# A change to a kernel

A Trainium2 kernel in Tile. Each change is traced through the code before it is run; then its result is given, and at the end why.

## The inputs

From the reference program:

~~~python
D_MODEL = 1024
BATCH = 1
SEQ = 1024
DEPTH = 2
CTX_LEN = 256
GRID_W = 64
NA_HEADS = 4
NA_HEAD_DIM = 64
NA_WIN_ROWS = 8
NA_WIN_COLS = 16
NA_QBLOCK_COLS = 16
NA_KBLOCK_COLS = 32
MLA_HEADS = 4
MLA_NOPE_DIM = 64
MLA_ROPE_DIM = 32
MLA_V_DIM = 64
MLA_Q_RANK = 256
MLA_KV_RANK = 128
MLA_QBLOCK = 128
CM_GROUPS = 4
CM_GROUP_DIM = 64
CM_CHUNK = 128
SC_WIDTH = 256
SC_TAPS = 3
NA_WIDTH = NA_HEADS * NA_HEAD_DIM
MLA_WIDTH = MLA_HEADS * MLA_V_DIM
CM_WIDTH = CM_GROUPS * CM_GROUP_DIM
D_MIX = NA_WIDTH + MLA_WIDTH + CM_WIDTH + SC_WIDTH
IN_SIZES = (NA_WIDTH, NA_WIDTH, NA_WIDTH, NA_WIDTH,
            MLA_Q_RANK, MLA_KV_RANK, MLA_ROPE_DIM, MLA_WIDTH,
            CM_WIDTH, CM_WIDTH, CM_WIDTH,
            SC_WIDTH, SC_WIDTH, SC_WIDTH, SC_WIDTH)
D_IN = sum(IN_SIZES)
IN_SPLIT_POINTS = tuple(int(s) for s in np.cumsum(IN_SIZES)[:-1])
ROPE_BASE = 10000.0
NORM_EPS = 1e-6
NEG_INF = -1e9
kernel_name = "hybrid_headgroup_diffusion_block"
def setup_inputs(seed: int = 0) -> dict:
    key = jax.random.key(seed)
    ks = jax.random.split(key, 24)
    f32 = jnp.float32
    def nrm(k, shape, scale):
        return jax.random.normal(k, shape, f32) * scale
    return {
        "x": nrm(ks[0], (BATCH, SEQ, D_MODEL), 1.0),
        "c": nrm(ks[1], (BATCH, D_MODEL), 1.0),
        "ctx": nrm(ks[2], (BATCH, CTX_LEN, D_MODEL), 1.0),
        "c_ctx": nrm(ks[3], (D_MODEL,), 1.0),
        "norm_g": 1.0 + nrm(ks[4], (DEPTH, D_MODEL), 0.02),
        "w_mod": nrm(ks[5], (DEPTH, D_MODEL, 3 * D_MODEL), 0.5 * D_MODEL ** -0.5),
        "b_mod": nrm(ks[6], (DEPTH, 3 * D_MODEL), 0.01),
        "w_in": nrm(ks[7], (DEPTH, D_MODEL, D_IN), D_MODEL ** -0.5),
        "na_rpb": nrm(ks[8], (DEPTH, NA_HEADS, 2 * NA_WIN_ROWS - 1, 2 * NA_WIN_COLS - 1), 0.1),
        "mla_qn_g": 1.0 + nrm(ks[9], (DEPTH, MLA_Q_RANK), 0.02),
        "mla_w_uq": nrm(ks[10], (DEPTH, MLA_Q_RANK, MLA_HEADS * (MLA_NOPE_DIM + MLA_ROPE_DIM)), MLA_Q_RANK ** -0.5),
        "mla_kvn_g": 1.0 + nrm(ks[11], (DEPTH, MLA_KV_RANK), 0.02),
        "mla_w_ukv": nrm(ks[12], (DEPTH, MLA_KV_RANK, MLA_HEADS * (MLA_NOPE_DIM + MLA_V_DIM)), MLA_KV_RANK ** -0.5),
        "cm_ln_g": 1.0 + nrm(ks[13], (DEPTH, CM_WIDTH), 0.02),
        "cm_w_s": nrm(ks[14], (DEPTH, CM_GROUPS, CM_CHUNK, CM_CHUNK), CM_CHUNK ** -0.5),
        "cm_b_s": 1.0 + nrm(ks[15], (DEPTH, CM_GROUPS, CM_CHUNK), 0.02),
        "sc_w": nrm(ks[16], (DEPTH, SC_TAPS, SC_WIDTH), SC_TAPS ** -0.5),
        "w_out": nrm(ks[17], (DEPTH, D_MIX, D_MODEL), D_MIX ** -0.5),
        "final_g": 1.0 + nrm(ks[18], (D_MODEL,), 0.02),
    }
def setup_inputs(seed=0):
    import zlib
    import numpy as np
    out = dict(_drawn_inputs(seed))
    spreads = {}
    factors = {'ctx': 4.721,
     'norm_g': 6.786,
     'b_mod': 5.656,
     'na_rpb': 64.0,
     'mla_qn_g': 45.49,
     'mla_w_uq': 4.696,
     'mla_kvn_g': 49.529,
     'cm_ln_g': 64.0,
     'cm_b_s': 64.0,
     'final_g': 8.28}
    for name, (base, spread) in spreads.items():
        noise = np.random.default_rng([zlib.crc32(name.encode()), seed]).standard_normal(out[name].shape)
        drawn = base * np.exp(spread * noise) if base else spread * noise
        out[name] = jnp.asarray(drawn.astype(out[name].dtype))
    for name, factor in factors.items():
        out[name] = (out[name] * factor).astype(out[name].dtype)
    return out
~~~

## The kernel

This version passes the check below. Parts that the changes do not touch are left out, as marked.

~~~python
from contextlib import ExitStack
import numpy as np
import concourse.bass as bass
import concourse.tile as tile
from concourse import mybir
from concourse.masks import make_identity
from concourse._compat import with_exitstack
F32 = mybir.dt.float32
F32R = mybir.dt.float32r
AF = mybir.ActivationFunctionType
ALU = mybir.AluOpType
AX = mybir.AxisListType
PSUM = bass.MemoryType.PSUM
DRAM = bass.MemoryType.DRAM
D = 1024
SEQ = 1024
CTX = 256
TOK = SEQ + CTX
DEPTH = 2
# ... lines 20 to 22 left out
KC = D // 128
CHUNKS = ((0, 512), (512, 512), (1024, 256))
# ... lines 25 to 31 left out
BLOCKS = ("cu0", "cu1", "cg0", "cg1", "dc0", "dh0", "db0", "dg0", "dc1", "dh1", "db1", "dg1",
          "ckv0", "cq0", "cq1", "ak0", "ak1", "aq0", "aq1", "bg0", "bg1", "ag0", "ag1")
KCS = (0, 8, 24, 32)
CLS = (0, 1, 1, 2)
V_NG, V_BM, V_QN, V_KV, V_LN, V_SC, V_FG = 0, 8, 32, 34, 35, 37, 43
# ... lines 37 to 51 left out
def _bias_index():
    out = np.empty((2, 3, 128, 384), np.int64)
    for half in range(2):
        for cls, cb in enumerate((0, 1, 3)):
# ... lines 56 to 61 left out
            kc = KCS[cb] + j
            rs = np.clip(r - 4, 0, 8)
# ... lines 64 to 71 left out
def backbone(ctx: ExitStack, tc: tile.TileContext, a, yT, dbg=None):
    nc = tc.nc
    pe, act, dve, pool, sp = nc.tensor, nc.scalar, nc.vector, nc.gpsimd, nc.sync
    dbg = dbg or {}
    const = ctx.enter_context(tc.tile_pool(name="const", bufs=1))
    sb = ctx.enter_context(tc.tile_pool(name="sb", bufs=1))
    ps = ctx.enter_context(tc.tile_pool(name="ps", bufs=1, space=PSUM))
    dr = ctx.enter_context(tc.tile_pool(name="dr", bufs=1, space=DRAM))
    uid = [0]
    BUFS = {"x": 20, "g": 24, "wr": 2, "wh": 2, "wl": 2, "st": 2, "tmp": 6, "pt": 3, "v1": 4, "s": 24}
    SIZE = {"x": 512, "g": 1024, "wr": 1024, "wh": 1152, "wl": 1152, "st": 1024, "tmp": 512, "pt": 512,
            "v1": 256, "s": 40}
    def T(tag, shape, dt=F32):
        uid[0] += 1
        n = int(np.prod(shape))
        assert n <= SIZE[tag], (tag, shape)
        t = sb.tile([128, SIZE[tag]], dt, tag=tag, name=f"{tag}{uid[0]}", bufs=BUFS[tag])
        v = t[:, :n]
        if len(shape) == 2:
            v = v.rearrange("p (a b) -> p a b", a=shape[0])
        elif len(shape) == 3:
            v = v.rearrange("p (a b c) -> p a b c", a=shape[0], b=shape[1])
        return v
    def PS(tag, shape):
        uid[0] += 1
        n = int(np.prod(shape))
        t = ps.tile([128, 512], F32, tag=tag, name=f"ps{tag}{uid[0]}", bufs={"b": 5, "t": 2, "v": 1}[tag])
        v = t[:, :n]
        if len(shape) == 2:
            v = v.rearrange("p (a b) -> p a b", a=shape[0])
        elif len(shape) == 3:
            v = v.rearrange("p (a b c) -> p a b c", a=shape[0], b=shape[1])
        return v
    def C(name, shape, dt=F32, bufs=1):
        uid[0] += 1
        return const.tile([128] + list(shape), dt, tag=name, name=f"{name}_{uid[0]}", bufs=bufs)
    def after(inst, prev):
        if prev is not None:
            tc.add_manual_dep(inst.ins, prev.ins.name,
                              mybir.DependencyInfo(mybir.DependencyClass.NoSync, mybir.DependencyReason.DATA),
                              reason="one accumulation group at a time in a bank")
        return inst
    def f(ap):
        return ap.bitcast(F32)
    def mm3(out, ops, prev=None):
        n = 3 * len(ops)
        i = 0
        last = None
        for lh, ll, rh, rl in ops:
            for l_, r_ in ((lh, rh), (lh, rl), (ll, rh)):
                m = pe.matmul(out, l_, r_, start=(i == 0), stop=(i == n - 1))
                if i == 0:
                    after(m, prev)
                last = m
                i += 1
        return last
    ident = C("ident", [128])
# ... lines 129 to 150 left out
    def bcast_rows(r, n):
        pb = PS("t", [n * 128])
        for i in range(n):
            pe.transpose(pb[:, i * 128:(i + 1) * 128], r[:, i:i + 1].to_broadcast([128, 128]), ident)
        return pb
    x = {}
    def xap(kc, c):
# ... lines 158 to 170 stand in the diff
            act.activation(acc[:, :n], xa, AF.Square)
        else:
            sq = T("tmp", [512])
            act.activation(sq[:, :n], xa, AF.Square)
            dve.tensor_tensor(acc[:, :n], acc[:, :n], sq[:, :n], ALU.add)
    def stats_finish(acc, n):
        nt = n // 128
        pss = PS("t", [nt, 2])
        for i in range(nt):
            pe.matmul(pss[:, i, :], acc[:, i * 128:(i + 1) * 128], ones, start=True, stop=True)
        v = T("s", [nt])
        dve.tensor_scalar(v, pss[:, :, 0], 1.0 / D, EPS, ALU.mult, ALU.add)
        pb = bcast_rows(rstd_of(v, nt), nt)
        bc = T("tmp", [512])
        act.copy(bc[:, :n], pb)
        return bc[:, :n]
    mod = {}
    vecs = {}
    def layer_vecs(l):
# ... lines 190 to 199 stand in the diff
                          start=(hf == 0), stop=(hf == 1))
        rows = T("v1", [256])
        act.copy(rows, pr)
        pc = PS("t", [2, 2])
        for i in range(2):
            pe.matmul(pc[:, i, :], rows[:, i * 128:(i + 1) * 128], sel, start=True, stop=True)
        m, v = mod[l], vecs[l]
        if gi < 8:
# ... lines 208 to 211 left out
        else:
            for i in range(2):
                fb = 2 * (gi - 8) + i
                dve.tensor_scalar(m["G"][:, fb, :], pc[:, i, :], v[:, V_BM + 16 + fb:V_BM + 17 + fb], None, ALU.add)
    def split(hi, lo, raw, hi_eng="act", lo_eng="pool"):
# ... lines 217 to 221 left out
    def w_block(src, scale=None, **k):
        raw = T("wr", [1024])
        sp.dma_start(raw, src)
        hi, lo = T("wh", [1024], F32R), T("wl", [1024], F32R)
        if scale is None:
            split(hi, lo, raw, **k)
        else:
            act.activation(hi, raw, AF.Copy, scale=scale)
            dve.scalar_tensor_tensor(lo, raw, scale, f(hi), ALU.mult, ALU.subtract)
        return hi.rearrange("p (k n) -> p k n", k=8), lo.rearrange("p (k n) -> p k n", k=8)
# ... lines 232 to 241 left out
    def make_h(l, c, bc, H):
        n = CHUNKS[c][1]
        cond = 0 if c < 2 else 1
        m = mod[l]
        for kc in range(KC):
            h_one(m, c, kc, cond, n, bc, H)
    def h_one(m, c, kc, cond, n, bc, H):
        if c < 2:
            H[c, kc] = T("g", [2, 512], F32R)
            hi, lo = H[c, kc][:, 0, :], H[c, kc][:, 1, :]
        else:
            if kc % 2 == 0:
                H[c, kc] = T("g", [2, 2, 256], F32R)
            t = H[c, kc - kc % 2]
            hi, lo = t[:, kc % 2, 0, :], t[:, kc % 2, 1, :]
        xa = xap(kc, c)
        tmp = T("tmp", [512])[:, :n]
# ... lines 259 to 264 stand in the diff
        def hap(c, kc, hl):
            if c < 2:
                return H[c, kc][:, hl, :]
            return H[c, kc - kc % 2][:, kc % 2, hl, :]
        def htok(t, kc, hl):
            c, o = (t // 4, (t % 4) * 128) if t < 8 else (2, (t - 8) * 128)
            return hap(c, kc, hl)[:, o:o + 128]
        wsT = C("wsT", [4, 128])
        sp.dma_start(wsT, a["wsT"][l])
        bs = C("bs", [2, 128])
        sp.dma_start(bs, a["bs"][l])
        scr = {k: dr.tile(s, F32, name=f"scr_{k}{l}", tag=f"scr_{k}{l}") for k, s in
               (("cq", [2, 256, TOK]), ("ck", [2, 128, TOK]), ("kr", [2, 64, TOK]), ("k", [2, 256, TOK]),
                ("q", [2, 256, TOK]), ("v", [TOK, 256]))}
        M = {}
        def map_(fc, c):
            if c < 2:
                if (fc, c) not in M:
                    M[fc, c] = T("x", [512])
                return M[fc, c]
            if (fc // 2, 2) not in M:
                M[fc // 2, 2] = T("x", [2, 256])
            return M[fc // 2, 2][:, fc % 2, :]
        all_chunks = (0, 1, 2) if not last else (0, 1)
        def proj(name, chunks, evac, scale=None):
            hi, lo = w_block(a["wtb"][l, BLOCKS.index(name)], scale)
            for c in chunks:
# ... lines 292 to 297 stand in the diff
            act.activation(sg, p, AF.Silu)
            m = map_(fc, c)
            pool.tensor_tensor(m, m, sg, ALU.mult)
# ... lines 301 to 309 stand in the diff
                mm3(p, [(htok(t, kc, 0), htok(t, kc, 1), wcv(kc, 0), wcv(kc, 1)) for kc in range(KC)])
                gv = T("v1", [4, 64])
                act.activation(gv, p.rearrange("p (g n) -> p g n", g=4), AF.Gelu)
                st6 = T("s", [4, 6])
                mv = T("s", [4, 2])
                for g in range(4):
                    dve.bn_stats(st6[:, g, :], gv[:, g, :])
                for g in range(4):
                    dve.bn_aggr(mv[:, g, :], st6[:, g, :])
# ... lines 319 to 339 stand in the diff
            proj(f"dc{j}", all_chunks, lambda c, p: act.copy(map_(fc, c), p))
            zl = T("g", [1024])
            zc = None if last else T("tmp", [256])
            def conv_in(c, p):
                z = zl[:, c * 512:(c + 1) * 512] if c < 2 else zc
                dve.tensor_tensor(z, p, map_(fc, c), ALU.mult)
            proj(f"dh{j}", all_chunks, conv_in)
            for c in all_chunks:
# ... lines 348 to 381 left out
        rq = C("rq", [2, 10], bufs=2)
        cqs = C("cqs", [2, 10])
        def cq_evac(c, p, j):
            o, n = CHUNKS[c]
            nt = n // 128
            sq = T("tmp", [512])[:, :n]
            act.activation(sq, p, AF.Square)
            st = T("st", [2, 512], F32R)[:, :, :n]
# ... lines 390 to 396 left out
        for j in range(2):
            proj(f"cq{j}", all_chunks, lambda c, p: cq_evac(c, p, j))
        nq = 8 if last else 10
        ve = T("s", [10])[:, :nq]
        dve.tensor_tensor(ve, cqs[:, 0, :nq], cqs[:, 1, :nq], ALU.add)
        dve.tensor_scalar(ve, ve, 1.0 / 256, EPS, ALU.mult, ALU.add)
        r = rstd_of(ve, nq)
        sm = float(np.float32(96) ** np.float32(-0.5))
        dve.tensor_scalar(rq[:, 0, :nq], r, sm, None, ALU.mult)
        dve.tensor_scalar(rq[:, 1, :nq], r, -sm, None, ALU.mult)
        wav = w_tok(a["wav"][l], 288)
        KR = T("tmp", [10, 32])
        for t in range(10):
            p = PS("b", [288])
            mm3(p, [(htok(t, kc, 0), htok(t, kc, 1), wav(kc, 0), wav(kc, 1)) for kc in range(KC)])
            sv = T("v1", [256])
            act.copy(sv, p[:, :256])
            spill(scr["v"][t * 128:(t + 1) * 128, :], sv)
            dve.tensor_copy(KR[:, t, :], p[:, 256:288])
        KRd = T("g", [8, 128])
        KRc = T("tmp", [2, 128])
        krt = T("tmp", [2, 8, 32])
# ... lines 419 to 422 left out
        for hh in range(2):
# ... lines 424 to 427 left out
        for c in range(3):
            o, n = CHUNKS[c]
            nt = n // 128
# ... lines 431 to 465 left out
        uqh, uql = T("wh", [2, 512], F32R), T("wl", [2, 512], F32R)
# ... lines 467 to 481 left out
        cq = {}
# ... lines 483 to 493 left out
        V = []
        for c in range(3):
            nt = CHUNKS[c][1] // 128
            vt = T("g", [nt, 256])
            for i in range(0, nt, 2):
                p = PS("b", [2, 256])
                prev = None
                for k in range(2):
                    s_ = slice((i + k) * 128, (i + k + 1) * 128)
                    prev = mm3(p[:, k, :], [(ck[c][:, 0, s_], ck[c][:, 1, s_], ukh[:, 256:], ukl[:, 256:])], prev)
                act.copy(vt[:, i:i + 2, :], p)
            V += [vt[:, i, :] for i in range(nt)]
# ... lines 506 to 512 stand in the diff
        def normalise(rs, nq_, m_view, pv, ncol, shape3=None):
            k = rs.shape[-1]
            ssum = T("s", [nq_, 2, 1])
            dve.tensor_reduce(ssum, rs, AX.X, ALU.add)
            rc = T("s", [nq_, 2, 1])
            dve.reciprocal(rc, ssum)
            pb = PS("t", [nq_ * 128])
            for q in range(nq_):
                rb = T("v1", [2, 64])
                dve.tensor_copy(rb, rc[:, q].to_broadcast([128, 2, 64]))
                pe.transpose(pb[:, q * 128:(q + 1) * 128], rb.rearrange("p h n -> p (h n)"), ident)
            g = T("tmp", [nq_ * 128])
            gv = g if shape3 is None else g.rearrange(shape3[0], **shape3[1])
            pbv = pb if shape3 is None else pb.rearrange(shape3[0], **shape3[1])
# ... lines 527 to 612 stand in the diff
            for hl in range(2):
                pool.dma_start(t[hl * 64:hl * 64 + 64], scr["k"][hl, h * 64:h * 64 + 64, 0:1024])
            ks_.append(t)
        kc_ = T("g", [4, 256], F32R)
        for hl in range(2):
            pool.dma_start(kc_[hl * 64:hl * 64 + 64],
                           scr["k"][hl, :, 1024:1280].rearrange("(h p) n -> p h n", p=64))
        vl = []
        for rg in range(4):
            t = T("g", [4, 256])
            for cb in range(4):
                src = scr["v"][rg * 256:(rg + 1) * 256, :].rearrange("(r c) n -> r c n", c=64)
# ... lines 625 to 627 left out
        vc_ = T("g", [2, 256])
        sp.dma_start(vc_, scr["v"][1024:1280, :].rearrange("(t p) n -> p t n", p=128))
        def na_ctx(pair):
            qd = T("st", [2, 2, 256], F32R)
# ... lines 632 to 638 left out
            for t in range(2):
                s_ = PS("b", [2, 256])
                prev = None
                for h in range(2):
                    for hl in range(2):
# ... lines 644 to 647 left out
                        prev = m
                nb = T("s", [2])
                dve.reduce_max(nb, s_, AX.X, negate=True)
                pc = T("tmp", [2, 256])
                for h in range(2):
                    act.activation(pc[:, h, :], s_[:, h, :], AF.Exp, bias=nb[:, h:h + 1],
                                   accum_out=rs[:, t, h, :])
                Pm[t] = pc
            pv = PS("v", [256])
            for kk in range(2):
                pt_ = PS("t", [2, 256])
# ... lines 659 to 661 left out
                PT = T("pt", [2, 256])
                evac(PT, pt_)
                for h in range(2):
                    hh = 2 * pair + h
                    pe.matmul(pv[h * 64:h * 64 + 64, :], vc_[:, kk, hh * 64:hh * 64 + 64], PT[:, h, :],
                              start=(kk == 0), stop=(kk == 1))
            normalise(rs, 2, map_(pair, 2), pv, 256)
# ... lines 669 to 744 stand in the diff
            for fc in range(8):
                if c < 2:
                    t = T("g", [2, 512], F32R)
                else:
                    if fc % 2 == 0:
                        tt = T("g", [2, 2, 256], F32R)
                    t = tt[:, fc % 2]
                m = map_(fc, c)
                act.copy(t[:, 0, :], m)
# ... lines 754 to 805 stand in the diff
    sp.dma_start(tab, a["tab"])
# ... lines 807 to 830 stand in the diff
    ca = np.ascontiguousarray
    f32 = np.float32
    o = {}
    o["xT"] = ca(i["x"][0].T)
    o["ctxT"] = ca(i["ctx"][0].T)
# ... lines 836 to 850 left out
    for gi in range(8):
        for s in range(2):
            g[:, gi, :, :, :, s, :] = wm[:, :, :, :, s, gi, :].transpose(0, 1, 3, 2, 4)
    for gi in range(8, 12):
# ... lines 855 to 878 left out
    bs = np.repeat(i["cm_b_s"].reshape(DEPTH, 2, 2, 1, 128), 64, axis=3)
# ... lines 880 to 890 left out
    yT = nc.dram_tensor("yT", (D, SEQ), F32, kind="ExternalOutput").ap()
# ... lines 892 to 901 left out
~~~

## The check

Each version is built for the chip and then run in the instruction-level simulator with its race detector on. The run must end, and the outputs must be finite and agree with the reference within bounds. A version can fail by a data race, a semaphore race, a deadlock, NaN or inf, wrong values, a read of memory that it has not written, or a refusal by the build. The simulator fills memory that was never written with NaN and refuses most reads of bytes that still belong to an earlier tile. Tile gives a tile its slot at its first write; tiles of one tag take their slots in the order in which the code first writes them, while other ready work may be reordered; a deadlock over slots is found when the kernel is built. The race detector takes semaphore waits and drains, with what follows from them, as order. Queue order serves between TensorE's matmuls and transposes, except in the row-tile case below; on another engine it does not order a compute instruction's write after an earlier compute instruction's read, whatever the distance. It also counts as data races, when nothing orders them, two engines on one PSUM bank and 32-partition quadrant, reads included; two matmuls from different row tiles of one tiling mode into one bank and quadrant; and two Pool instructions in which different Q7 cores both read or both write the same 16 partitions, the cores being counted from each operand's start partition. A wait on an engine's compute instruction covers its earlier compute instructions. Most reads of SBUF or PSUM bytes last written under another tensor's name are refused, padding included.

## Change 1, to the kernel above

~~~diff
--- before.py
+++ after.py
@@ -158,13 +158,15 @@
         if c < 2:
             return x[kc, c]
         return x[kc // 2, 2][:, kc % 2, :]
-    for c in range(2):
-        for kc in range(KC):
-            x[kc, c] = T("x", [512])
-            sp.dma_start(x[kc, c], a["xT"][kc * 128:(kc + 1) * 128, c * 512:(c + 1) * 512])
-    for kp in range(4):
-        x[kp, 2] = T("x", [2, 256])
-        sp.dma_start(x[kp, 2], a["ctxT"][kp * 256:(kp + 1) * 256, :].rearrange("(k p) n -> p k n", p=128))
+    def load_x(c):
+        if c < 2:
+            for kc in range(KC):
+                x[kc, c] = T("x", [512])
+                sp.dma_start(x[kc, c], a["xT"][kc * 128:(kc + 1) * 128, c * 512:(c + 1) * 512])
+        else:
+            for kp in range(4):
+                x[kp, 2] = T("x", [2, 256])
+                sp.dma_start(x[kp, 2], a["ctxT"][kp * 256:(kp + 1) * 256, :].rearrange("(k p) n -> p k n", p=128))
     def sumsq_add(acc, kc, xa):
         n = xa.shape[-1]
         if kc == 0:
@@ -190,10 +192,10 @@
         vecs[l] = C("vecs", [NV], bufs=2)
         sp.dma_start(vecs[l], a["vecs"][l])
         mod[l] = {k: C("mod" + k, [8, 2], bufs=2) for k in "ABG"}
-    def mod_group(l, gi):
+    def mod_group(l, gi, tag="wr"):
         pr = PS("t", [256])
         for hf in range(2):
-            w = T("wr", [4, 256])
+            w = T(tag, [4, 256])
             sp.dma_start(w, a["wmod"][l, gi, hf].rearrange("p (k n) -> p k n", k=4))
             for k in range(4):
                 pe.matmul(pr[32 * k:32 * k + 32, :], sc[:, hf * 4 + k, :], w[:, k, :],
@@ -259,6 +261,7 @@
         dve.scalar_tensor_tensor(tmp, xa, m["A"][:, kc, cond:cond + 1], bc, ALU.mult, ALU.mult)
         act.activation(hi, tmp, AF.Identity, bias=m["B"][:, kc, cond:cond + 1])
         dve.scalar_tensor_tensor(lo, tmp, m["B"][:, kc, cond:cond + 1], f(hi), ALU.add, ALU.subtract)
+    fillers = []
     def layer(l, H):
         last = l == DEPTH - 1
         v = vecs[l]
@@ -292,6 +295,8 @@
                 p = PS("b", [CHUNKS[c][1]])
                 mm3(p, [(hi[:, kc, :], lo[:, kc, :], hap(c, kc, 0), hap(c, kc, 1)) for kc in range(KC)])
                 evac(c, p)
+            if fillers:
+                fillers.pop(0)()
         def gate(c, p, fc):
             n = CHUNKS[c][1]
             sg = T("tmp", [512])[:, :n]
@@ -301,9 +306,10 @@
         for j in range(2):
             proj(f"cu{j}", all_chunks, lambda c, p: act.activation(map_(4 + j, c), p, AF.Gelu))
         wcv = w_tok(a["wcv"][l], 256)
-        for c in all_chunks:
+        vns = {}
+        def cv_tokens(c):
             nt = CHUNKS[c][1] // 128
-            sgp = [PS("b", [nt, 128]) for _ in range(2)]
+            vns[c] = T("g", [nt, 4, 64])
             for i in range(nt):
                 t = c * 4 + i
                 p = PS("b", [256])
@@ -319,21 +325,31 @@
                 ve = T("s", [4])
                 dve.tensor_scalar(ve, mv[:, :, 1], EPS, None, ALU.add)
                 r = rstd_of(ve, 4)
-                vn = T("v1", [4, 64])
                 for g in range(4):
-                    dve.tensor_scalar(vn[:, g, :], gv[:, g, :], mv[:, g, 0:1], r[:, g:g + 1],
+                    dve.tensor_scalar(vns[c][:, i, g, :], gv[:, g, :], mv[:, g, 0:1], r[:, g:g + 1],
                                       ALU.subtract, ALU.mult)
-                for g in range(4):
-                    pe.matmul(sgp[g // 2][(g % 2) * 64:(g % 2) * 64 + 64, i, :], vn[:, g, :], wsT[:, g, :],
-                              start=True, stop=True)
+        def cv_gate(c):
+            nt = CHUNKS[c][1] // 128
             for j in range(2):
+                sgp = PS("b", [nt, 128])
+                for i in range(nt):
+                    for g in (2 * j, 2 * j + 1):
+                        pe.matmul(sgp[(g % 2) * 64:(g % 2) * 64 + 64, i, :], vns[c][:, i, g, :], wsT[:, g, :],
+                                  start=True, stop=True)
                 t2 = T("tmp", [nt, 128])
-                dve.scalar_tensor_tensor(t2, sgp[j], v[:, V_LN + j:V_LN + j + 1],
+                dve.scalar_tensor_tensor(t2, sgp, v[:, V_LN + j:V_LN + j + 1],
                                          bs[:, j, :].unsqueeze(1).to_broadcast([128, nt, 128]), ALU.mult, ALU.add)
                 m = map_(4 + j, c).rearrange("p (t n) -> p t n", n=128)
                 pool.tensor_tensor(m, m, t2, ALU.mult)
+        for c in all_chunks:
+            cv_tokens(c)
+            if c > 0:
+                cv_gate(c - 1)
+        cv_tail = [lambda: cv_gate(all_chunks[-1])]
         for j in range(2):
             proj(f"cg{j}", all_chunks, lambda c, p: gate(c, p, 4 + j))
+            while cv_tail:
+                cv_tail.pop()()
         for j in range(2):
             fc = 6 + j
             w = [v[:, V_SC + 3 * j + i:V_SC + 3 * j + i + 1] for i in range(3)]
@@ -506,7 +522,7 @@
         ev = [0]
         def evac(dst, src):
             ev[0] += 1
-            if ev[0] % 3 == 0:
+            if ev[0] % 2 == 0:
                 dve.tensor_copy(dst, src)
             else:
                 act.copy(dst, src)
@@ -527,86 +543,117 @@
             pvv = pv if shape3 is None else pv.rearrange(shape3[0], **shape3[1])
             dve.tensor_tensor(gv, pbv, m_view, ALU.mult)
             dve.tensor_tensor(m_view, pvv, gv, ALU.mult)
-        def mla_unit(pair, K, q0, cidx, keys):
-            o = q0 - CHUNKS[cidx][0]
-            p = PS("b", [2, 256])
-            prev = None
-            for h in range(2):
-                s_ = slice((2 * pair + h) * 128, (2 * pair + h + 1) * 128)
-                prev = mm3(p[:, h, :], [(uqh[:, k, s_], uql[:, k, s_], cq[cidx, k][:, 0, o:o + 256],
-                                         cq[cidx, k][:, 1, o:o + 256]) for k in range(2)], prev)
-            qt = T("tmp", [2, 256])
-            if cidx < 2:
-                dve.tensor_tensor(qt, p, tab[:, q0:q0 + 256].unsqueeze(1).to_broadcast([128, 2, 256]), ALU.mult)
-            else:
-                dve.tensor_scalar(qt, p, tabc, None, ALU.mult)
-            Q = T("st", [2, 2, 256], F32R)
-            act.copy(Q[:, 0], qt)
-            pool.tensor_tensor(Q[:, 1], qt, f(Q[:, 0]), ALU.subtract)
-            nk = sum(CHUNKS[c][1] for c in keys) // 128
-            rs = T("s", [2, 2, len(keys)])
-            Pm = {}
-            for h in range(2):
-                for t in range(2):
-                    tq = q0 // 128 + t
-                    qs = slice(t * 128, t * 128 + 128)
-                    mx = T("s", [len(keys)])
-                    sps = []
-                    for i, c in enumerate(keys):
-                        s_ = PS("b", [CHUNKS[c][1]])
-                        mm3(s_, [(Q[:, 0, h, qs], Q[:, 1, h, qs], K[h, c][:, 0, :], K[h, c][:, 1, :])])
-                        dve.reduce_max(mx[:, i:i + 1], s_, AX.X)
-                        sps.append(s_)
-                    nb = T("s", [2])
-                    if len(keys) > 1:
-                        dve.reduce_max(nb[:, 0:1], mx, AX.X)
-                    else:
-                        nb[:, 0:1]
-                    src = nb[:, 0:1] if len(keys) > 1 else mx[:, 0:1]
-                    dve.tensor_tensor(nb[:, 1:2], src, rq[:, 1, tq:tq + 1], ALU.mult)
-                    pl = T("g", [1024]) if len(keys) > 1 else None
-                    pc = T("v1", [256])
-                    for i, c in enumerate(keys):
-                        dst = pl[:, c * 512:(c + 1) * 512] if c < 2 else pc
-                        act.activation(dst, sps[i], AF.Exp, bias=nb[:, 1:2], scale=rq[:, 0, tq:tq + 1],
-                                       accum_out=rs[:, t, h, i:i + 1])
-                    for kk in range(8):
-                        if pl is not None:
-                            Pm[h, t, kk] = pl[:, kk * 128:(kk + 1) * 128]
-                    for kk in range(2):
-                        Pm[h, t, 8 + kk] = pc[:, kk * 128:(kk + 1) * 128]
-            pv = PS("v", [256])
-            ks = [kk for kk in range(10) if (0, 0, kk) in Pm]
-            for n_, kk in enumerate(ks):
-                pt_ = PS("t", [2, 256])
-                for h in range(2):
-                    for t in range(2):
-                        pe.transpose(pt_[:, h, t * 128:(t + 1) * 128], Pm[h, t, kk], ident)
-                PT = T("pt", [2, 256])
-                evac(PT, pt_)
-                for h in range(2):
-                    hh = 2 * pair + h
-                    pe.matmul(pv[h * 64:h * 64 + 64, :], V[kk][:, hh * 64:hh * 64 + 64], PT[:, h, :],
-                              start=(n_ == 0), stop=(n_ == len(ks) - 1))
-            normalise(rs, 2, map_(2 + pair, cidx)[:, o:o + 256], pv, 256)
-        for pair in range(2):
-            K = {}
+        Ks = {}
+        def mla_keys(pair):
+            K = Ks[pair] = {}
+            kctx = T("g", [2, 2, 256], F32R)
             for c in (2, 0, 1):
                 o, n = CHUNKS[c]
                 p = PS("b", [n])
                 s_ = slice(pair * 128, pair * 128 + 128)
                 mm3(p, [(ukh[:, s_], ukl[:, s_], ck[c][:, 0, :], ck[c][:, 1, :])])
                 for h in range(2):
-                    t = T("g", [2, n], F32R)
+                    t = T("g", [2, n], F32R) if c < 2 else kctx[:, h]
                     K[h, c] = t
                     hs = slice(h * 64, h * 64 + 64)
                     act.copy(t[0:64, 0, :], p[hs])
                     dve.tensor_tensor(t[0:64, 1, :], p[hs], f(t[0:64, 0, :]), ALU.subtract)
                     pool.dma_start(t[64:128], scr["kr"][:, :, o:o + n].rearrange("h p n -> p h n"))
+        class Mla:
+            def __init__(self, pair, q0, cidx, keys):
+                self.pair, self.q0, self.cidx, self.keys = pair, q0, cidx, keys
+                self.o = q0 - CHUNKS[cidx][0]
+                self.ks = list(range(10)) if len(keys) > 1 else [8, 9]
+                self.P, self.pts = {}, {}
+            def prep(self):
+                if self.pair not in Ks:
+                    mla_keys(self.pair)
+                pair, q0, cidx, o = self.pair, self.q0, self.cidx, self.o
+                p = PS("b", [2, 256])
+                prev = None
+                for h in range(2):
+                    s_ = slice((2 * pair + h) * 128, (2 * pair + h + 1) * 128)
+                    prev = mm3(p[:, h, :], [(uqh[:, k, s_], uql[:, k, s_], cq[cidx, k][:, 0, o:o + 256],
+                                             cq[cidx, k][:, 1, o:o + 256]) for k in range(2)], prev)
+                qt = T("tmp", [2, 256])
+                if cidx < 2:
+                    dve.tensor_tensor(qt, p, tab[:, q0:q0 + 256].unsqueeze(1).to_broadcast([128, 2, 256]), ALU.mult)
+                else:
+                    dve.tensor_scalar(qt, p, tabc, None, ALU.mult)
+                self.Q = T("st", [2, 2, 256], F32R)
+                act.copy(self.Q[:, 0], qt)
+                dve.tensor_tensor(self.Q[:, 1], qt, f(self.Q[:, 0]), ALU.subtract)
+                self.rs = T("s", [2, 2, len(self.keys)])
+            def scores(self, h, t):
+                keys, K, Q = self.keys, Ks[self.pair], self.Q
+                tq = self.q0 // 128 + t
+                qs = slice(t * 128, t * 128 + 128)
+                mx = T("s", [len(keys)])
+                sps = []
+                for i, c in enumerate(keys):
+                    s_ = PS("b", [CHUNKS[c][1]])
+                    mm3(s_, [(Q[:, 0, h, qs], Q[:, 1, h, qs], K[h, c][:, 0, :], K[h, c][:, 1, :])])
+                    dve.reduce_max(mx[:, i:i + 1], s_, AX.X)
+                    sps.append(s_)
+                nb = T("s", [2])
+                src = mx[:, 0:1]
+                if len(keys) > 1:
+                    dve.reduce_max(nb[:, 0:1], mx, AX.X)
+                    src = nb[:, 0:1]
+                dve.tensor_tensor(nb[:, 1:2], src, rq[:, 1, tq:tq + 1], ALU.mult)
+                pl = T("g", [1024]) if len(keys) > 1 else None
+                pc = T("v1", [256])
+                for i, c in enumerate(keys):
+                    dst = pl[:, c * 512:(c + 1) * 512] if c < 2 else pc
+                    act.activation(dst, sps[i], AF.Exp, bias=nb[:, 1:2], scale=rq[:, 0, tq:tq + 1],
+                                   accum_out=self.rs[:, t, h, i:i + 1])
+                for kk in self.ks:
+                    self.P[h, t, kk] = (pl[:, kk * 128:(kk + 1) * 128] if kk < 8
+                                        else pc[:, (kk - 8) * 128:(kk - 7) * 128])
+            def transpose(self, n):
+                kk = self.ks[n]
+                pt_ = PS("t", [2, 256])
+                for h in range(2):
+                    for t in range(2):
+                        pe.transpose(pt_[:, h, t * 128:(t + 1) * 128], self.P[h, t, kk], ident)
+                self.pts[n] = T("pt", [2, 256])
+                evac(self.pts[n], pt_)
+            def values(self, n):
+                kk = self.ks[n]
+                if n == 0:
+                    self.pv = PS("v", [256])
+                for h in range(2):
+                    hh = 2 * self.pair + h
+                    pe.matmul(self.pv[h * 64:h * 64 + 64, :], V[kk][:, hh * 64:hh * 64 + 64],
+                              self.pts[n][:, h, :], start=(n == 0), stop=(n == len(self.ks) - 1))
+            def finish(self):
+                normalise(self.rs, 2, map_(2 + self.pair, self.cidx)[:, self.o:self.o + 256], self.pv, 256)
+        units = []
+        for pair in range(2):
             if not last:
-                mla_unit(pair, K, 1024, 2, (2,))
+                units.append(Mla(pair, 1024, 2, (2,)))
             for qb in range(4):
-                mla_unit(pair, K, qb * 256, qb // 2, (0, 1, 2))
+                units.append(Mla(pair, qb * 256, qb // 2, (0, 1, 2)))
+        units[0].prep()
+        for i in range(4):
+            units[0].scores(i // 2, i % 2)
+        units[1].prep()
+        for u, un in enumerate(units):
+            nxt = units[u + 1] if u + 1 < len(units) else None
+            todo = [(i // 2, i % 2) for i in range(4)] if nxt else []
+            n = len(un.ks)
+            un.transpose(0)
+            for k in range(n):
+                if k + 1 < n:
+                    un.transpose(k + 1)
+                un.values(k)
+                if todo and (k % 2 == 1 or n < 4):
+                    nxt.scores(*todo.pop(0))
+            while todo:
+                nxt.scores(*todo.pop(0))
+            un.finish()
+            if u + 2 < len(units):
+                units[u + 2].prep()
         ks_ = []
         for h in range(4):
             t = T("g", [1024], F32R)
@@ -669,76 +716,103 @@
         if not last:
             for pair in range(2):
                 na_ctx(pair)
-        def na_half(half):
-            for pair in range(2):
-                qd = []
+        class Na:
+            groups = {}
+            def __init__(self, half, pair, cb):
+                self.half, self.pair, self.cb = half, pair, cb
+            def group(self):
+                k = (self.half, self.pair)
+                if k not in self.groups:
+                    qd = []
+                    for h in range(2):
+                        hh = 2 * self.pair + h
+                        t = T("g", [2, 512], F32R)
+                        for dup in range(2):
+                            pool.dma_start(t[dup * 64:dup * 64 + 64],
+                                           scr["q"][:, hh * 64:hh * 64 + 64, self.half * 512:self.half * 512 + 512]
+                                           .rearrange("l p n -> p l n"))
+                        qd.append(t)
+                    self.groups[k] = dict(qd=qd, rs=T("s", [4, 2, 2]), prev=None)
+                return self.groups[k]
+            def scores(self):
+                half, pair, cb = self.half, self.pair, self.cb
+                g = self.group()
+                qd, rs = g["qd"], g["rs"]
+                qs = slice(cb * 128, cb * 128 + 128)
+                mx = T("s", [2, 2])
+                pl = self.pl = T("g", [2, 384])
+                pc = self.pc = T("tmp", [2, 256])
+                bt = T("g", [2, 384])
+                sp.dma_start(bt, a["nab"][l, 2 * pair:2 * pair + 2, half, CLS[cb]].rearrange("h p n -> p h n"))
                 for h in range(2):
                     hh = 2 * pair + h
-                    t = T("g", [2, 512], F32R)
-                    for dup in range(2):
-                        pool.dma_start(t[dup * 64:dup * 64 + 64],
-                                       scr["q"][:, hh * 64:hh * 64 + 64, half * 512:half * 512 + 512]
-                                       .rearrange("l p n -> p l n"))
-                    qd.append(t)
-                pv = PS("v", [4, 128])
-                pvprev = None
-                rs = T("s", [4, 2, 2])
-                for cb in range(4):
-                    qs = slice(cb * 128, cb * 128 + 128)
-                    mx = T("s", [2, 2])
-                    pl = T("g", [2, 384])
-                    pc = T("tmp", [2, 256])
-                    for h in range(2):
-                        hh = 2 * pair + h
-                        bt = T("tmp", [384])
-                        sp.dma_start(bt, a["nab"][l, hh, half, CLS[cb]])
-                        s_ = PS("b", [384])
-                        kl = (ks_[hh][:, half * 256:half * 256 + 768].rearrange("p (r c) -> p r c", c=64)
-                              [:, :, KCS[cb]:KCS[cb] + 32])
-                        for hl in range(2):
-                            pe.matmul(s_, qd[h][:, hl, qs], kl, start=(hl == 0), stop=(hl == 1))
-                        dve.tensor_tensor_reduce(pl[:, h, :], s_, bt, 1.0, -3.0e38, ALU.add, ALU.max,
-                                                 mx[:, h, 0:1])
-                    s_ = PS("b", [2, 256])
-                    prev = None
-                    for h in range(2):
-                        for hl in range(2):
-                            m = pe.matmul(s_[:, h, :], qd[h][:, hl, qs], kc_[:, 2 * pair + h, :],
-                                          start=(hl == 0), stop=(hl == 1))
-                            if hl == 0:
-                                after(m, prev)
-                            prev = m
-                    dve.reduce_max(mx[:, :, 1:2], s_, AX.X)
-                    nb = T("s", [2, 1])
-                    dve.reduce_max(nb, mx, AX.X, negate=True)
-                    for h in range(2):
-                        act.activation(pl[:, h, :], pl[:, h, :], AF.Exp, bias=nb[:, h, :],
-                                       accum_out=rs[:, cb, h, 0:1])
-                        act.activation(pc[:, h, :], s_[:, h, :], AF.Exp, bias=nb[:, h, :],
-                                       accum_out=rs[:, cb, h, 1:2])
-                    jobs = [(i, h) for i in range(5) for h in range(2)]
-                    pts = {}
-                    for b0 in range(0, 10, 4):
-                        js = jobs[b0:b0 + 4]
-                        pt_ = PS("t", [len(js), 128])
-                        for k, (i, h) in enumerate(js):
-                            src = pl[:, h, i * 128:i * 128 + 128] if i < 3 else pc[:, h, (i - 3) * 128:(i - 2) * 128]
-                            pe.transpose(pt_[:, k, :], src, ident)
-                        PT = T("pt", [len(js), 128])
-                        evac(PT, pt_)
-                        for k, (i, h) in enumerate(js):
-                            hh = 2 * pair + h
-                            vs = (vl[half + i][:, cb, hh * 64:hh * 64 + 64] if i < 3
-                                  else vc_[:, i - 3, hh * 64:hh * 64 + 64])
-                            m = pe.matmul(pv[h * 64:h * 64 + 64, cb, :], vs, PT[:, k, :],
-                                          start=(i == 0), stop=(i == 4))
-                            if i == 0:
-                                after(m, pvprev)
-                            lastm = m
-                    pvprev = lastm
-                mv_ = map_(pair, half).rearrange("p (r b n) -> p b r n", r=8, b=4)
-                normalise(rs, 4, mv_, pv.rearrange("p b n -> p (b n)"), 512,
-                          ("p (b r n) -> p b r n", dict(b=4, r=8)))
+                    s_ = PS("b", [384])
+                    kl = (ks_[hh][:, half * 256:half * 256 + 768].rearrange("p (r c) -> p r c", c=64)
+                          [:, :, KCS[cb]:KCS[cb] + 32])
+                    for hl in range(2):
+                        pe.matmul(s_, qd[h][:, hl, qs], kl, start=(hl == 0), stop=(hl == 1))
+                    dve.tensor_tensor_reduce(pl[:, h, :], s_, bt[:, h, :], 1.0, -3.0e38, ALU.add, ALU.max,
+                                             mx[:, h, 0:1])
+                s_ = PS("b", [2, 256])
+                prev = None
+                for h in range(2):
+                    for hl in range(2):
+                        m = pe.matmul(s_[:, h, :], qd[h][:, hl, qs], kc_[:, 2 * pair + h, :],
+                                      start=(hl == 0), stop=(hl == 1))
+                        if hl == 0:
+                            after(m, prev)
+                        prev = m
+                dve.reduce_max(mx[:, :, 1:2], s_, AX.X)
+                nb = T("s", [2, 1])
+                dve.reduce_max(nb, mx, AX.X, negate=True)
+                for h in range(2):
+                    act.activation(pl[:, h, :], pl[:, h, :], AF.Exp, bias=nb[:, h, :], accum_out=rs[:, cb, h, 0:1])
+                    act.activation(pc[:, h, :], s_[:, h, :], AF.Exp, bias=nb[:, h, :], accum_out=rs[:, cb, h, 1:2])
+            jobs = [[(i, h) for i in range(5) for h in range(2)][b0:b0 + 4] for b0 in (0, 4, 8)]
+            def transpose(self, n):
+                js = self.jobs[n]
+                pt_ = PS("t", [len(js), 128])
+                for k, (i, h) in enumerate(js):
+                    src = (self.pl[:, h, i * 128:i * 128 + 128] if i < 3
+                           else self.pc[:, h, (i - 3) * 128:(i - 2) * 128])
+                    pe.transpose(pt_[:, k, :], src, ident)
+                self.PT = T("pt", [len(js), 128])
+                evac(self.PT, pt_)
+                return self.PT
+            def values(self, n, PT):
+                g = self.group()
+                if n == 0 and self.cb == 0:
+                    g["pv"] = PS("v", [4, 128])
+                pv = g["pv"]
+                for k, (i, h) in enumerate(self.jobs[n]):
+                    hh = 2 * self.pair + h
+                    vs = (vl[self.half + i][:, self.cb, hh * 64:hh * 64 + 64] if i < 3
+                          else vc_[:, i - 3, hh * 64:hh * 64 + 64])
+                    m = pe.matmul(pv[h * 64:h * 64 + 64, self.cb, :], vs, PT[:, k, :],
+                                  start=(i == 0), stop=(i == 4))
+                    if i == 0:
+                        after(m, g["prev"])
+                    last_m = m
+                if n == 2:
+                    g["prev"] = last_m
+                    if self.cb == 3:
+                        mv_ = map_(self.pair, self.half).rearrange("p (r b n) -> p b r n", r=8, b=4)
+                        normalise(g["rs"], 4, mv_, pv.rearrange("p b n -> p (b n)"), 512,
+                                  ("p (b r n) -> p b r n", dict(b=4, r=8)))
+        na_units = [Na(half, pair, cb) for half in range(2) for pair in range(2) for cb in range(4)]
+        def na_run(hook):
+            na_units[0].scores()
+            for u, un in enumerate(na_units):
+                nxt = na_units[u + 1] if u + 1 < len(na_units) else None
+                p0 = un.transpose(0)
+                p1 = un.transpose(1)
+                if nxt:
+                    nxt.scores()
+                un.values(0, p0)
+                p2 = un.transpose(2)
+                un.values(1, p1)
+                un.values(2, p2)
+                hook(u)
         def merged(c):
             mg = {}
             n = CHUNKS[c][1]
@@ -754,52 +828,86 @@
                 pool.tensor_tensor(t[:, 1, :], m, f(t[:, 0, :]), ALU.subtract)
                 mg[fc] = t
             return mg
-        def out_proj(chunks):
-            mgs = {c: merged(c) for c in chunks}
-            acc = {c: T("tmp", [512]) for c in chunks}
-            for fb in range(8):
-                hi, lo = w_block(a["wout"][l, fb])
-                for c in chunks:
-                    o, n = CHUNKS[c]
-                    cond = 0 if c < 2 else 1
-                    p = PS("b", [n])
-                    mm3(p, [(hi[:, fc, :], lo[:, fc, :], mgs[c][fc][:, 0, :], mgs[c][fc][:, 1, :])
-                            for fc in range(8)])
-                    rows = slice(fb * 128, fb * 128 + 128)
-                    if c < 2:
+        mgs, accs, Hn = {}, {}, {}
+        def out_block(fb, chunks):
+            hi, lo = w_block(a["wout"][l, fb])
+            rows = slice(fb * 128, fb * 128 + 128)
+            for key in chunks:
+                c, s0, n = key
+                o = CHUNKS[c][0] + s0
+                cond = 0 if c < 2 else 1
+                if key not in accs:
+                    accs[key] = T("tmp", [512])
+                p = PS("b", [n])
+                mm3(p, [(hi[:, fc, :], lo[:, fc, :], mgs[c][fc][:, 0, s0:s0 + n], mgs[c][fc][:, 1, s0:s0 + n])
+                        for fc in range(8)])
+                if c < 2:
+                    if s0 == 0:
                         x[fb, c] = T("x", [512])
-                        src = (a["xT"] if l == 0 else x1)[rows, o:o + n]
-                    else:
-                        if fb % 2 == 0:
-                            x[fb // 2, 2] = T("x", [2, 256])
-                        src = a["ctxT"][rows, :]
-                    xa = xap(fb, c)
-                    sp.dma_start(xa, src)
-                    dve.scalar_tensor_tensor(xa, p, mod[l]["G"][:, fb, cond:cond + 1], xa, ALU.mult, ALU.add)
-                    if not last and c < 2:
-                        sp.dma_start(x1[rows, o:o + n], xa)
-                    sumsq_add(acc[c], fb, xa)
-            return acc
-        def finish(c, acc, Hn):
-            n = CHUNKS[c][1]
-            bc = stats_finish(acc, n)
+                    src = (a["xT"] if l == 0 else x1)[rows, o:o + n]
+                else:
+                    if fb % 2 == 0:
+                        x[fb // 2, 2] = T("x", [2, 256])
+                    src = a["ctxT"][rows, :]
+                xa = xap(fb, c)[:, s0:s0 + n]
+                sp.dma_start(xa, src)
+                dve.scalar_tensor_tensor(xa, p, mod[l]["G"][:, fb, cond:cond + 1], xa, ALU.mult, ALU.add)
+                if not last and c < 2:
+                    sp.dma_start(x1[rows, o:o + n], xa)
+                sumsq_add(accs[key], fb, xa)
+                if last:
+                    act.activation(xa, xa, AF.Copy, scale=v[:, V_FG + fb:V_FG + fb + 1])
+        def finish(key):
+            c, s0, n = key
+            bc = stats_finish(accs[key], n)
             if not last:
                 make_h(l + 1, c, bc, Hn)
-            else:
+                return
+            o = CHUNKS[c][0] + s0
+            for fb in range(8):
+                xa = xap(fb, c)[:, s0:s0 + n]
+                (pool if fb % 3 == 2 else dve).tensor_tensor(xa, xa, bc, ALU.mult)
+                sp.dma_start(yT[fb * 128:fb * 128 + 128, o:o + n], xa)
+        def hook(u):
+            if u == 7:
+                mgs[0] = merged(0)
+        na_run(hook)
+        k0 = (0, 0, 512)
+        for fb in range(8):
+            out_block(fb, [k0])
+        mgs[1] = merged(1)
+        if not last:
+            mgs[2] = merged(2)
+            ks2 = [(1, 0, 512), (2, 0, 256)]
+            for fb in range(8):
+                out_block(fb, ks2)
+                if fb == 0:
+                    finish(k0)
+            for k in ks2:
+                finish(k)
+        else:
+            for i in range(2):
+                k = (1, 256 * i, 256)
                 for fb in range(8):
-                    xa = xap(fb, c)
-                    dve.scalar_tensor_tensor(xa, xa, v[:, V_FG + fb:V_FG + fb + 1], bc, ALU.mult, ALU.mult)
-                    sp.dma_start(yT[fb * 128:fb * 128 + 128, c * 512:c * 512 + 512], xa)
-        Hn = {}
-        na_half(0)
-        na_half(1)
-        acc = out_proj((0,))
-        finish(0, acc[0], Hn)
-        acc = out_proj((1,) if last else (1, 2))
-        finish(1, acc[1], Hn)
-        if not last:
-            finish(2, acc[2], Hn)
+                    out_block(fb, [k])
+                    if fb == 0:
+                        finish(k0 if i == 0 else (1, 0, 256))
+            finish((1, 256, 256))
         return Hn
+    layer_vecs(0)
+    bcs = []
+    for c in range(3):
+        load_x(c)
+        n = CHUNKS[c][1]
+        acc = T("tmp", [512])
+        for kc in range(KC):
+            sumsq_add(acc, kc, xap(kc, c))
+        bcs.append(stats_finish(acc, n))
+    H = {}
+    for kc in range(KC):
+        mod_group(0, kc, "g")
+        for c in range(3):
+            h_one(mod[0], c, kc, 0 if c < 2 else 1, CHUNKS[c][1], bcs[c], H)
     tabt = C("tabt", [2, 8, 32])
     sp.dma_start(tabt, a["tabt"])
     tab = C("tab", [1024])
@@ -807,24 +915,9 @@
     tabc = C("tabc", [1])
     sp.dma_start(tabc, a["tabc"])
     x1 = dr.tile([D, SEQ], F32, name="x1", tag="x1")
-    layer_vecs(0)
-    bcs = []
-    for c in range(3):
-        n = CHUNKS[c][1]
-        acc = T("tmp", [512])
-        for kc in range(KC):
-            sumsq_add(acc, kc, xap(kc, c))
-        bcs.append(stats_finish(acc, n))
-    H = {}
-    for kc in range(KC):
-        mod_group(0, kc)
-        for c in range(3):
-            h_one(mod[0], c, kc, 0 if c < 2 else 1, CHUNKS[c][1], bcs[c], H)
-    for gi in range(8, 12):
-        mod_group(0, gi)
     layer_vecs(1)
-    for gi in range(12):
-        mod_group(1, gi)
+    fillers += [lambda gi=gi: mod_group(0, gi) for gi in range(8, 12)]
+    fillers += [lambda gi=gi: mod_group(1, gi) for gi in range(12)]
     for l in range(DEPTH):
         H = layer(l, H)
 def _layout(i):
~~~

### Trace

1. Hunks in order.
   - Loads of `x` move into `load_x(c)`; tag `x`, 20 slots.
   - `mod_group` gains `tag`, `wr` by default.
   - A list `fillers` is added; each `proj` pops one.
   - `cv` part: `vn` (`v1`) becomes `vns[c]` (`g`, 1024 elements); `cv_gate` runs a chunk later, with one `b` bank per `j`.
   - `evac` alternates engines by 2 instead of 3.
   - MLA: `mla_unit` becomes class `Mla`, with `scores` of the next unit inside the value loop of the current one. Tags `g`, `v1`, `b`, `t`, `pt`, `v`, `st`, `s`, `tmp`.
   - NA: class `Na`, also pipelined; `bt` moves from `tmp` to `g`.
   - Output: `out_block`/`finish` by (chunk, start, width), with `merged(0)` in a hook.
   - Start-up: loads and statistics come first, and `mod` groups become fillers.

2. Start-up. `x[kc, c]` is written by the DMA in `load_x(c)` before `sumsq_add(acc, kc, xap(kc, c))`. H takes 8 + 8 + 4 = 20 `g` slots, and `mod_group(0, kc, "g")` adds two that are released by its matmuls: 22 of 24. `tab`, `tabc` and `x1` are assigned before `layer` is called. This closes.

3. Fillers. 4 + 12 = 16 entries; `BLOCKS` has 23 names. Who writes `mod[0]["G"]` before `out_block` reads it? The first four pops, at `cu0`, `cu1`, `cg0`, `cg1`. Groups of `mod[1]` need 12 more. The printed calls are `cu`, `cg`, `dc`, `dh` and `cq`, 10 in all; the remaining calls are in lines left out, so the total of 16 is probable from `BLOCKS` but not printed. Inside a filler, `pr` and `pc` are two `t` tiles; `pr` is released by `act.copy(rows, pr)`. No cycle there.

4. `cv` hunk. `vns` adds at most 3 `g` tiles to 20 H tiles: 23 of 24. `cv_gate(c - 1)` reads tiles that `cv_tokens(c - 1)` wrote in full (all `i`, all `g`). `sgp` matmuls each have `start=True, stop=True`, so nothing accumulates and a cleared bit does no harm. `cv_tail` runs the last chunk once, after `cg0`; the products on `map_(4 + j, c)` commute up to rounding. Closed.

5. MLA, tag `g`. What is held: `ck` 3, `cq` 5 at most, `V` 3, K 4 + `kctx` 1 = 5, together 16 (the allocation of `cq` and `ck` is left out; tiles of 1024 elements fit only `g`-sized tags). During unit u, the four `pl` of `un` are held until kk = 7 is transposed, which happens at k = 6. `nxt.scores` runs at k = 1, 3, 5, 7: three new `pl` by k = 5, so 16 + 4 + 3 = 23, one under the count. The fourth follows the release. K of pair 1 is made by `units[5].prep()` at the end of u = 3, after unit 4's scores, so pair 0's K is free. No deadlock from `g` on this count.

6. MLA, tag `v1`. `BUFS` has `"v1": 4` and the diff does not alter it. `scores` does `pc = T("v1", [256])` for every (h, t), so one unit holds four. Their last readers are the transposes for kk = 8 and 9: `else pc[:, (kk - 8) * 128:(kk - 7) * 128]`.
   First trip, layer 0, u = 0: `units[0]` is the context unit with `ks = [8, 9]`, n = 2. `scores` of unit 0 fill all four `v1` slots. In the loop: `transpose(0)`, `transpose(1)`, `values(0)`, then `nxt.scores(0, 0)`, `values(1)`, `nxt.scores(0, 1)`, then the `while todo` for two more. Can unit 1's `pc` get slots? Yes: unit 0's two transposes read its four `pc` and release them, with `t` 2 slots and `pt` 3 slots enough. Unit 1's four `pc` then hold all four `v1` slots. That part closes; what comes next in the same tag does not.

7. `un.finish()` of unit 0 calls `normalise`, which has
   `rb = T("v1", [2, 64])`, `dve.tensor_copy(rb, ...)`,
   `pe.transpose(pb[:, q * 128:(q + 1) * 128], rb..., ident)` with `pb = PS("t", [nq_ * 128])`.
   In code order `rb` is the fifth `v1` tile after unit 0's were released, behind unit 1's four. Its first write needs one of unit 1's `pc` released, so it needs unit 1's transposes for kk = 8 and 9.
   Could those run before `rb` is written? They write `pt_ = PS("t", [2, 256])` tiles that the code first writes after `pb`. Tag `t` is served in order, and `pb`'s first write is the transpose that reads `rb`. So: `rb` waits for `pc` of unit 1, whose reading transposes wait for `t` tiles behind `pb`, and `pb` waits for `rb`.

8. Does any reordering break that cycle? Suppose the `t` order did not bind. Unit 1's ten transposes each need a `pt` slot; there are 3, released by `values(n)`. Unit 1's `values(0)` first writes `self.pv = PS("v", [256])`, one slot, still held by unit 0's `pv` until `dve.tensor_tensor(m_view, pvv, gv, ALU.mult)` inside that same `normalise`. Only `pts` 0, 1 and 2 can be made, and kk = 8 is `ks[8]`. So a second cycle closes over `v` and `pt`. The old `mla_unit` called `normalise` after its own transposes and before the next unit's scores, which left `v1` free.

9. Does it depend on u = 0? A middle trip, u = 2: unit 3's scores are issued at k = 1, 3, 5, 7. The first `pc` of unit 3 waits for unit 2's kk = 8 and 9 transposes, which can go ahead as they need no `v1`. Then unit 3's four `pc` again precede `rb` of unit 2. Same cycle. The last trip has no `nxt` and would be fine. The first trip already stops.

10. The other places, briefly. NA: 10 persistent `g` tiles, 2 `qd`, 2 `pl`, 1 `bt` and 8 of `mgs[0]` make 23. Its `normalise` finds `v1` free, since `pc` there is `tmp`. `merged(0)` at u = 7 follows `normalise` of both pairs of half 0. Output: `mgs[1]`, `mgs[2]` and `Hn` reach 20 `g`, and `x` tiles are released by `merged`. In `finish`, `pool` works on SBUF operands only. Nothing there is met before step 7.

11. The fault of step 7 follows from printed counts (`v1` 4, `t` 2, `pt` 3, `v` 1) and from code order, so it holds on every schedule, and slot deadlocks are found at build, ahead of any race or value. The forecast is a deadlock over slots: unit 0's `normalise` cannot get a `v1` slot for `rb`, all four being held by unit 1's `pc`.

Verdict before the run: it deadlocks (chance of passing: 4 in 100).

### Result

The version deadlocked.

~~~text
DeadlockException: Deadlock detected!
Tile x1548_7369 (needed by I-7370, InstDMACopy from kernel.py::853) is waiting for a slot of tag 'x' of pool 'sb' (bufs=20); all of that tag's slots are held by x181_603, x183_630, x185_657, x195_710, x197_737, x339_1633, x341_1660, x343_1687, x395_2077, x397_2104, x613_3731, x615_3758, x617_3785, x622_3818, x624_3845, x630_3904, x632_3931, x634_3958, x639_3991, x641_4018.
Tile wh1544_7339 (needed by I-7341, InstTensorCopy from kernel.py::220) is waiting for a slot of tag 'wh' of pool 'sb' (bufs=2); all of that tag's slots are held by wh644_4048, wh647_4056.
Tile wr1555_7412 (needed by I-7413, InstDMACopy from kernel.py::226) is waiting for a slot of tag 'wr' of pool 'sb' (bufs=2); all of that tag's slots are held by wr1543_7337, wr1549_7374.
Tile v1733_4353 (needed by I-4354, InstTensorCopy from kernel.py::538) is waiting for a slot of tag 'v1' of pool 'sb' (bufs=4); all of that tag's slots are held by v1708_4270, v1715_4296, v1722_4320, v1729_4344.
If the tiles on a line above must be live at the same time, raise bufs= for their tag or give some of them another tag.
  line 992, in kernel: build(nc, arrays)
  line 985, in build: with tile.TileContext(nc) as tc:
~~~

## Trying a fix

Step 7 found this fault. On the message's last tile line, `v1733_4353` is unit 0's `rb`, first written at line 538; its four `v1` holders are unit 1's `pc`. The `x`, `wh` and `wr` lines belong to later output work. `rb` needs a slot outside `v1`.

~~~diff
--- before.py
+++ after.py
@@ -535,5 +535,5 @@
             pb = PS("t", [nq_ * 128])
             for q in range(nq_):
-                rb = T("v1", [2, 64])
+                rb = T("tmp", [2, 64])
                 dve.tensor_copy(rb, rc[:, q].to_broadcast([128, 2, 64]))
                 pe.transpose(pb[:, q * 128:(q + 1) * 128], rb.rearrange("p h n -> p (h n)"), ident)
~~~

`rb` now draws on six `tmp` slots, shared in MLA with `qt` and `g`, in NA with `pc`; each `rb` goes after its transpose. `v1` then serves only `pc` in MLA, released by the current unit's transposes, which need neither `v1` nor `b`. SBUF totals do not change. The main risk is a later fault in NA, output or layer 1 that the deadlock hid; passing is likelier than not. Chance of passing: 72 in 100.

The patched version passed the check.

The run confirms that with `rb` in `tmp` no deadlock is left and the check passes; the patched version was not run on a chip. The patch cures the fault for the check and keeps the pipelining.

"`rb` needs a slot outside `v1`" is too strong: by count a fifth `v1` slot would also serve if SBUF has the 1024 bytes a partition for it, which no run tested.

## Why change 1 failed

The deciding rule is that tiles of one tag take slots in the code's first-write order, stated under The check, and that a slot comes free only after its tile's last use, here by its last reader. Here those readers write `t` tiles that stand behind `pb`, and the first write of `pb` reads the waiting `rb`.

On a chip. The build stops while the instructions are being ordered, so no program exists and nothing reaches a chip.

The trace in hindsight. Steps 6 and 7 decided it. Recounted from the code, they hold.

Also recounted: `g` 16 + 4 + 3 = 23 in step 5, 10 + 2 + 2 + 1 + 8 = 23 in step 10, and ten printed `proj` calls in step 3.

Step 3's total of 16 pops and step 5's `cq` and `ck` counts rested on left-out lines. The patched version keeps `g`, the fillers and the order of `ks` as they were, so its pass shows that they bring no slot deadlock; it does not prove the counts themselves.

The second cycle of step 8, over `v` and `pt`, is not named in the message. With `rb` in `tmp`, unit 0's `normalise` can finish and release `pv`, so that cycle is cut as well. In a middle trip the next unit's `pc` still waits for the current unit's transposes of kk 8 and 9, as step 9 says, but `rb` no longer waits behind it for a `v1` slot.

To carry over. When a loop is pipelined so that the next unit's tiles are first written before the current unit's closing step, count each tag that both use. Where its slots run out, check that what frees the held ones does not itself wait for that closing step, by the order in another tag or for a slot that the step has yet to free.
